# A change to a kernel

A Trainium2 kernel in Tile. Each change is traced through the code before it is run; then its result is given, and at the end why.

## The inputs

From the reference program:

~~~python
D_MODEL = 1024
BATCH = 1
SEQ = 1024
DEPTH = 2
N_MIXERS = 4
N_PER_MIXER = tuple((DEPTH - m + N_MIXERS - 1) // N_MIXERS for m in range(N_MIXERS))
PLE_DIM = 256
ROPE_THETA = 10000.0
EPS = 1e-6
Q_BLOCK = 128
D_FF = (-((-8 * D_MODEL) // 3) + 255) // 256 * 256
GLA_HEADS = 4
GLA_DK = D_MODEL // 2
GLA_DV = D_MODEL
GLA_HK = GLA_DK // GLA_HEADS
GLA_HV = GLA_DV // GLA_HEADS
GLA_RANK = 16
GLA_TAU = 16.0
GLA_CHUNK = 64
GLA_IN = 2 * GLA_DK + 2 * GLA_DV + 2 * GLA_RANK
DIFF_HEAD_DIM = 64
DIFF_HEADS = D_MODEL // (2 * DIFF_HEAD_DIM)
DIFF_IN = 3 * D_MODEL
SSD_D_INNER = 2 * D_MODEL
SSD_HEAD_DIM = 64
SSD_HEADS = SSD_D_INNER // SSD_HEAD_DIM
SSD_GROUPS = 8
SSD_STATE = 128
SSD_CONV = 5
SSD_CHUNK = 128
SSD_CONV_DIM = SSD_D_INNER + 2 * SSD_GROUPS * SSD_STATE
SSD_IN = SSD_D_INNER + SSD_CONV_DIM + 2 * SSD_HEADS
DIL_PAIRS = ((128, 1), (512, 4), (2048, 16))
DIL_GROUPS = len(DIL_PAIRS)
DIL_HEADS = 16
DIL_HEAD_DIM = 64
DIL_IN = 3 * DIL_GROUPS * DIL_WIDTH
~~~

The reference program's inputs, by name, type and shape:

~~~text
x: float32 [1, 1024, 1024]
p: float32 [2, 1, 1024, 256]
norm_mix: float32 [2, 1024]
norm_ffn: float32 [2, 1024]
ffn_w_in: float32 [2, 1024, 5632]
ffn_w_out: float32 [2, 2816, 1024]
ple_norm: float32 [2, 1024]
ple_w_gate: float32 [2, 1024, 1024]
ple_w_proj: float32 [2, 256, 1024]
gla_w_in: float32 [1, 1024, 3104]
gla_w_gate_f: float32 [1, 16, 512]
gla_b_gate_f: float32 [1, 512]
gla_w_gate_b: float32 [1, 16, 512]
gla_b_gate_b: float32 [1, 512]
gla_g_out: float32 [1, 256]
gla_w_out: float32 [1, 1024, 1024]
diff_w_in: float32 [1, 1024, 3072]
diff_g_q: float32 [1, 2, 64]
diff_g_k: float32 [1, 2, 64]
diff_lam_q1: float32 [1, 64]
diff_lam_k1: float32 [1, 64]
diff_lam_q2: float32 [1, 64]
diff_lam_k2: float32 [1, 64]
diff_g_sub: float32 [1, 128]
diff_w_out: float32 [1, 1024, 1024]
ssd_w_in: float32 [0, 1024, 6208]
ssd_conv_w: float32 [0, 5, 4096]
ssd_conv_b: float32 [0, 4096]
ssd_dt_bias_f: float32 [0, 32]
ssd_a_log_f: float32 [0, 32]
ssd_dt_bias_b: float32 [0, 32]
ssd_a_log_b: float32 [0, 32]
ssd_d: float32 [0, 32]
ssd_g_norm: float32 [0, 2048]
ssd_w_out: float32 [0, 2048, 1024]
dil_w_in: float32 [0, 1024, 9216]
dil_g_q: float32 [0, 3, 64]
dil_g_k: float32 [0, 3, 64]
dil_w_out: float32 [0, 1024, 1024]
~~~

## The kernel

This version passes the check below. Parts that the changes do not touch are left out, as marked.

~~~python
import itertools
import math
from contextlib import ExitStack
import concourse.bass as bass
import concourse.tile as tile
from concourse import mybir
from concourse._compat import with_exitstack
F32 = mybir.dt.float32
F32R = mybir.dt.float32r
U32 = mybir.dt.uint32
AF = mybir.ActivationFunctionType
ALU = mybir.AluOpType
AX = mybir.AxisListType
PSUM = bass.MemoryType.PSUM
DRAM = bass.MemoryType.DRAM
P = 128
S = 1024
D = 1024
KT = D // P
NT = S // P
DFF = 2816
NJ = DFF // P
NG = NJ // 2
EPS = 1e-6
GH = 4
GDV = 256
# ... lines 27 to 34 left out
ALL = slice(None)
# ... lines 36 to 41 left out
def f32(ap):
    return ap.bitcast(F32)
def sl(i, n=P):
    return slice(i * n, (i + 1) * n)
def both(pair, *idx):
    return pair[0][idx], pair[1][idx]
# ... lines 48 to 58 left out
):
# ... lines 60 to 62 left out
    const = ctx.enter_context(tc.tile_pool(name="const", bufs=1))
    praw = ctx.enter_context(tc.tile_pool(name="praw", bufs=4))
    pw = ctx.enter_context(tc.tile_pool(name="pw", bufs=6))
    ph = ctx.enter_context(tc.tile_pool(name="ph", bufs=8))
# ... lines 67 to 69 left out
    dram = ctx.enter_context(tc.tile_pool(name="dram", bufs=1, space=DRAM))
# ... lines 71 to 75 left out
    const.tile([P, 24], F32, name="pad0")
# ... lines 77 to 82 left out
    def ptA(name):
        return psA.tile([P, 2, 512], F32, tag="A", name=name)
    def ptB(name):
        return psB.tile([P, 512], F32, tag="B", name=name)
    def ht(name, shape=None):
        return ph.tile([P] + (shape or [D]), F32, tag="h", name=name)
    def rawt(name, shape=None):
        return praw.tile([P] + (shape or [D]), F32, tag="raw", name=name)
    def open_pool(name, side="left"):
        return tc.alloc_tile_pool(name=name, bufs=1, side=side, reuse_waits="tile")
    def hi_lo(src, hi, lo, lo_eng=None):
        nc.scalar.copy(hi, src)
        (lo_eng or nc.vector).tensor_tensor(lo, src, f32(hi), ALU.subtract)
    def load_w(src, shape, name, pair=None, lo_eng=None):
        raw = rawt(name + "_raw", shape)
        nc.sync.dma_start(raw, src)
        pair = pair or tuple(pw.tile([P] + shape, F32R, tag="w", name=f"{name}{i}") for i in range(2))
# ... lines 100 to 105 left out
    def block_t(pool, name, bufs=2):
        return pool.tile([P, 4, D], F32R, tag="x", name=name, bufs=bufs)
    def load_wout(w, pools, bufs, name, engs, lead=1):
        wo, raw = [], {}
        for k in range(-1, KT):
# ... lines 111 to 113 left out
            if k >= 0:
                if k % 4 == 0:
                    blk = [block_t(pools[k // 4], f"{name}{k}{z}", bufs) for z in range(2)]
# ... lines 117 to 119 left out
    def mm3(ps, lhs, rhs, start, stop, **kw):
        (lh, ll), (rh, rl) = lhs, rhs
        nc.tensor.matmul(ps, lh, rl, start=start, stop=False, **kw)
        nc.tensor.matmul(ps, ll, rh, start=False, stop=False, **kw)
        nc.tensor.matmul(ps, lh, rh, start=False, stop=stop, **kw)
# ... lines 125 to 130 left out
        g = const.tile([P, D], F32, tag="grow", name=name)
# ... lines 132 to 150 left out
    def half_tiles(pool, half, name, bufs=2):
# ... lines 152 to 161 left out
    def run(gen):
        last = None
        for last in gen:
# ... lines 165 to 170 left out
    def gla(hx, hx_pool, gain):
        w_in, w_out = gla_w_in[0], gla_w_out[0]
# ... lines 173 to 175 left out
        ob = pool.tile([P, NT, GDV], F32, name="ob")
# ... lines 177 to 191 left out
            c = const.tile([P, D], F32, tag="grow", name="gc")
# ... lines 193 to 201 left out
        class W:
# ... lines 203 to 210 left out
            def split(self, i, eng=nc.gpsimd):
                raw = self.raw.pop(i)
                pools = [(self.pool, self.tag), (self.pool, self.tag) if self.kt == KT else (ph, "h")]
                pair = tuple(z.tile([P, self.nk, self.ncol], F32R, tag=tag, name=f"{self.name}_{i}{j}")
                             for j, (z, tag) in enumerate(pools))
                nc.scalar.copy(pair[0], raw)
                flat = [z.rearrange("p k c -> p (k c)") for z in (pair[1], raw, f32(pair[0]))]
                for c in range(2):
                    eng.tensor_tensor(*(z[:, sl(c, self.nk * self.ncol // 2)] for z in flat), ALU.subtract)
                self.pair[i] = pair
# ... lines 221 to 247 left out
        def ple_proj(w, nm):
            raw, done = {}, None
            def evac(t, ps):
                for n in range(2):
                    r = pool.tile([P, 512], F32, tag="r", name=f"{nm}o{t}{n}", bufs=2)
                    nc.scalar.copy(r, ps[:, n, :])
                    nc.sync.dma_start(pp_dram[0][sl(t), sl(n, 512)], r)
# ... lines 255 to 258 left out
            def split(t):
                pair = pool.tile([P, 2, 2, P], F32R, tag="v", name=f"{nm}h{t}", bufs=7)
                hi_lo(raw[t // 2][:, :, sl(t % 2)], pair[:, 0], pair[:, 1])
                return pair[:, 0], pair[:, 1]
# ... lines 263 to 334 left out
        st = {}
# ... lines 336 to 344 left out
        def gx(h, d, half):
            tmp = st["gt", h, d, half]
            nc.scalar.activation(tmp[:, 0, :], tmp[:, 0, :], AF.Exp, scale=-1.0)
        def gl(h, d):
            for half in range(2):
                tmp = st["gt", h, d, half]
                nc.scalar.activation(tmp[:, 0, :], tmp[:, 0, :], AF.Ln, bias=1.0)
        def gs(h, d, half, eng=nc.gpsimd):
            tmp = st["gt", h, d, half]
# ... lines 354 to 393 left out
        def lo(x):
            qk = st["qk", x]
            nc.vector.tensor_tensor(qk[1], st["ex", x], f32(qk[0]), ALU.subtract)
        def kup(x):
            st["kp", x] = ps = ptB("kups%d_%d_%d" % x)[:, :P]
            nc.tensor.transpose(ps, st["ex", x][:, 1, :], ident)
        def kuh(x):
            pair_t(x, "ku", [P], 2)
            nc.scalar.copy(st["ku", x][0], st["kp", x])
        def kul(x):
            ku = st["ku", x]
            nc.vector.tensor_tensor(ku[1], st.pop(("kp", x)), f32(ku[0]), ALU.subtract)
        def vvh(x):
            pair_t(x, "vv", [GDV], 2)
            nc.scalar.copy(st["vv", x][0], vt[x[0], x[2]])
        def vvl(x):
            vv = st["vv", x]
            nc.vector.tensor_tensor(vv[1], vt[x[0], x[2]], f32(vv[0]), ALU.subtract)
        def sp(x):
            qk = st["qk", x]
            st["sp", x] = ps = ptB("sps%d_%d_%d" % x)[:, :P]
            mm3(ps, both(qk, ALL, 1), both(qk, ALL, 0), True, True)
# ... lines 416 to 421 left out
        def ph_(x):
            if x[1] == 0:
                pair_t(x, "p", [P], 2)
                nc.scalar.copy(st["p", x][0], scores[:, x[2], :])
        def pl(x):
            if x[1] == 0:
                p_ = st["p", x]
                nc.vector.tensor_tensor(p_[1], scores[:, x[2], :], f32(p_[0]), ALU.subtract)
# ... lines 430 to 437 left out
        def up(x):
            if not is_last(x):
                st["up", x] = ps = ptB("ups%d_%d_%d" % x)[:, :GDV]
                mm3(ps, st["ku", x], st["vv", x], True, True)
        def w(x):
# ... lines 443 to 448 left out
            else:
                y = prev(x)
                nc.vector.scalar_tensor_tensor(w_, st["w", y], alpha(y), ps, ALU.mult, ALU.add)
# ... lines 452 to 455 left out
        def sl_(x):
            if not is_last(x):
                s = st["s", x]
                nc.vector.scalar_tensor_tensor(s[1], st["w", x], alpha(x), f32(s[0]), ALU.mult, ALU.subtract)
        def op(x):
# ... lines 461 to 463 left out
            st["o", x] = ps = ptB("ops%d_%d_%d" % x)[:, :GDV]
            if d == 0:
                mm3(ps, st["p", x], st["vv", x], True, is_first(x))
            if not is_first(x):
                mm3(ps, both(st["qk", x], ALL, 0), st["s", prev(x)], d == 1, True)
        def oev(x):
            if x[1] == 1 and not is_first(x):
                nc.scalar.copy(ob[:, x[2], :], st.pop(("o", x)))
        def oad(x):
            h, d, t = x
            if d == 0:
# ... lines 475 to 478 left out
                else:
                    nc.vector.tensor_tensor(o, ob[:, t, :], ps, ALU.add)
        def osq(x):
            h, d, t = x
            if d == 0:
                nc.scalar.activation(ob[:, t, :], st["oo", x], AF.Square, accum_out=rs[:, h, t:t + 1])
        def og(x):
            h, d, t = x
            if d == 0:
                o = st.pop(("oo", x))
                nc.gpsimd.tensor_tensor(o, o, gcon["gout"], ALU.mult)
                nc.sync.dma_start(o_dram[sl(t), sl(h, GDV)], o)
                c = slice(t, t + 1) if h == GH - 1 else ALL
                if t == NT - 1 or h == GH - 1:
                    nc.gpsimd.tensor_scalar(rs[:, h, c], rs[:, h, c], 1.0 / GDV, EPS, ALU.mult, ALU.add)
# ... lines 494 to 499 left out
        def load_z():
            wz["raw"] = raw = rawt("wz_raw", [KT, 32])
            nc.sync.dma_start(raw, w_cols(w_in, 0, KT, 3072, 32))
        def split_z():
            wz["pair"] = pair = tuple(pw.tile([P, KT, P], F32R, tag="w", name=f"wz{i}") for i in range(2))
            all_, high = (z.rearrange("p k (i c) -> p k i c", c=32) for z in pair)
            raw = wz.pop("raw")
            nc.scalar.copy(all_[:, :, 0:3, :], raw.unsqueeze(2).broadcast_to([P, KT, 3, 32]))
            nc.gpsimd.tensor_tensor(all_[:, :, 3, :], raw, f32(all_[:, :, 0, :]), ALU.subtract)
            nc.scalar.copy(high[:, :, 0:3, :], f32(all_[:, :, 0:3, :]))
            nc.vector.tensor_tensor(high[:, :, 3, :], raw, raw, ALU.subtract)
# ... lines 511 to 515 left out
        def LX(t):
            xs[t] = ht(f"x{t}")
# ... lines 518 to 520 left out
        def SQ(t):
            ss = tiny.tile([P, 1], F32, tag="ss", name=f"nx{t}ss")
            nc.scalar.activation(ptA(f"nx{t}sq").rearrange("p a b -> p (a b)"), xs[t], AF.Square, accum_out=ss)
            rst[t] = rstd_of(ss, 1, 1.0 / D, f"nx{t}r")
        def MU(t):
            nc.vector.scalar_tensor_tensor(xs[t], xs[t], rst.pop(t), xs["g"], ALU.mult, ALU.mult)
        def TR(t):
            transpose_t(xs.pop(t), *hx_t(hx, t), f"nx{t}")
        def VM(t):
            if t % 2:
                vps[t // 2] = ptB(f"v0ps{t}").rearrange("p (b f) -> p b f", f=GDV)
            ps = vps[t // 2]
            for k in range(KT):
                mm3(ps[:, t % 2, :], hx_kt(hx, k, t), wv.at(k), k == 0, k == KT - 1)
            if t % 2 == 0:
                v_out(0)(t, ps)
        def ZM(half):
            ps = ptB(f"z{half}")
            for k in range(KT):
                for w, xk in zip(wz["pair"], hx_k(hx, k, half)):
                    nc.tensor.matmul(ps, w[:, k], xk, start=k == 0 and w is wz["pair"][0], stop=k == KT - 1 and w is wz["pair"][1])
            nc.scalar.copy(zT[:, sl(half, 512)], ps)
            low = zT[32:64, sl(half, 512)]
            nc.vector.tensor_tensor(low, ps[32:64, :], f32(low), ALU.subtract)
        def QK(n, half):
            if n not in qkps:
                qkps[n] = ptA(f"{n}0ps")
            for k in range(KT):
                mm3(qkps[n][:, half, :], {"q": wq, "k": wk}[n].at(k), hx_k(hx, k, half), k == 0, k == KT - 1)
            if half == 0:
                t = ht(n + "0T", [2, 512])
                {"q": qT, "k": kT}[n][0] = t.rearrange("p a b -> p (a b)")
                nc.scalar.copy(t, qkps[n])
# ... lines 554 to 560 left out
        def pump(amount):
            nonlocal due
            due += amount
            while due > 0:
                c = next(filler, None)
                if c is None:
# ... lines 567 to 580 left out
        def gate_l(t):
            new = ht if t < 2 else rawt
# ... lines 583 to 585 left out
        def gate_c(t):
            o, r = go.pop(t)
            nc.scalar.activation(r, r, AF.Silu)
            for h in range(GH):
                nc.vector.scalar_tensor_tensor(o[:, h, :], o[:, h, :], rs[:, h, t:t + 1], r[:, h, :], ALU.mult, ALU.mult)
            return o.rearrange("p a b -> p (a b)")
        wgen = load_wout(w_out, (hx_pool, hx_pool), 4, "gwo", (nc.vector, nc.gpsimd, nc.vector, nc.vector), 4)
        tiles = out_tiles(hs, x, wo, gate_l, gate_c, "go")
        calls, tick, LO, LEAD = 0, 0, len(steps), 7
        def core_step(s):
            nonlocal calls, tick
            for name, off in order:
                i = s + off
                if name == "F":
# ... lines 600 to 604 left out
                    if s >= LO:
                        if (tick in (0, LEAD) or tick >= 2 * LEAD and calls == KT + 1) and len(done) < 5:
                            done.extend(t for t in (next(tiles),) if t is not None)
                        tick += 1
                elif name == "W":
# ... lines 610 to 612 left out
                elif name[0] == "g":
# ... lines 614 to 616 left out
                elif 0 <= i < len(steps):
                    core[name](steps[i])
        start_ops = {
            "LX": LX, "GL": GL, "SQ": SQ, "MU": MU, "TR": TR, "VM": VM, "ZM": ZM,
            "wvL": lambda i: wv.load((i,)), "wqL": wq.load, "wkL": wk.load, "zL": load_z, "wgL": load_gates, "CL": load_consts,
            "wvS": lambda i: wv.split(i), "wvV": lambda i: wv.split(i, nc.vector), "wqS": lambda: wq.split(0),
            "wkS": lambda: wk.split(0), "wqV": lambda: wq.split(0, nc.vector), "wkV": lambda: wk.split(0, nc.vector),
# ... lines 624 to 630 left out
        with tc.manual_schedule(engines={E.PE, E.DVE, E.Activation, E.Pool}):
            for token in START.split():
# ... lines 633 to 639 left out
    def out_tiles(hs, h_dram, wo, load, comp, nm):
        src, pair = {}, {}
        for i in range(NT + 2):
            if i == 0:
                load(0)
            if i + 1 < NT:
                load(i + 1)
            if i < NT:
                hs.append(ht(f"{nm}h{i}"))
                nc.sync.dma_start(hs[i], h_dram[sl(i), :])
            if 1 <= i <= NT:
                pair[i - 1] = tuple(pw.tile([P, KT, P], F32R, tag="w", name=f"{nm}t{i}{j}") for j in range(2))
                transpose_t(src.pop(i - 1), pair[i - 1][0], pair[i - 1][1], f"{nm}t{i - 1}")
            if i < NT:
                src[i] = comp(i)
            if i >= 2:
                t = i - 2
                if (t, -1) in mid:
                    mid[t, -1]()
                for n in range(2):
                    ps = ptA(f"{nm}{t}{n}")[:, 0, :]
                    for k in range(KT):
                        mm3(ps, both(pair[t], ALL, k), both(wo[k], ALL, sl(n, 512)), k == 0, k == KT - 1)
                        if k % 2:
                            yield None
                    nc.vector.tensor_tensor(hs[t][:, sl(n, 512)], hs[t][:, sl(n, 512)], ps, ALU.add)
                    if (t, n) in mid:
                        mid[t, n]()
            yield i - 2
# ... lines 669 to 675 stand in the diff
        lo_half, hi_half = sl(0, 512), sl(1, 512)
        st = {}
        def nsq(t):
            nc.sync.dma_start(h_mid[sl(t), :], hs[t])
            if dbg is not None:
                nc.sync.dma_start(dbg[3 * layer, sl(t), :], hs[t])
            junk = pw.tile([P, D], F32, tag="w", name=f"nf{layer}{t}sq")
            ss = tiny.tile([P, 1], F32, tag="ss", name=f"nf{layer}{t}ss")
            nc.scalar.activation(junk, hs[t], AF.Square, accum_out=ss)
            st["r", t] = rstd_of(ss, 1, 1.0 / D, f"nf{layer}{t}r")
            st["xn", t] = junk if t == NT - 1 else hs[t]
        def nmul(t):
            nc.vector.scalar_tensor_tensor(st["xn", t], hs[t], st.pop(("r", t)), g, ALU.mult, ALU.mult)
            hs[t] = st.pop(("xn", t))
        def turn(src, t, i):
            ps = ptB(f"nf{layer}{t}t{i}").rearrange("p (k t) -> p k t", t=P)
            for k in range(4):
                nc.tensor.transpose(ps[:, k, :], src[:, sl(k)], ident)
            return ps
        def put(p, src, t, lo_eng=None):
            c = t // 2
            hi_lo(src.rearrange("p (k t) -> p k t", t=P) if len(src.shape) == 2 else src,
                  T[p][:, :, sl(c)], T[p][:, :, sl(4 + c)], lo_eng)
        def flat(ps):
            return ps.rearrange("p k t -> p (k t)")
        def put_x(t):
            if t % 2 == 0:
                for i, p in enumerate((1, 2)):
                    ps = turn(hs[t][:, sl(i, 512)], t, i)
                    put(p, ps, t)
                    nc.scalar.copy(hs[t][:, sl(i, 512)], flat(ps))
                return
            e, o = hs[t - 1], hs[t]
            a, b = (turn(o[:, sl(i, 512)], t, i) for i in range(2))
            t2 = pw.tile([P, 512], F32, tag="w", name=f"nf{layer}{t}t2")
            nc.scalar.copy(o[:, hi_half], flat(b))
            nc.vector.tensor_tensor(e[:, lo_half], flat(a), e[:, lo_half], ALU.subtract)
            nc.vector.tensor_tensor(o[:, lo_half], o[:, hi_half], flat(a), ALU.subtract)
            nc.vector.tensor_tensor(t2, o[:, hi_half], e[:, lo_half], ALU.subtract)
            nc.gpsimd.tensor_tensor(e[:, hi_half], e[:, hi_half], t2, ALU.subtract)
            put(6, t2, t)
            put(7, o[:, lo_half], t)
        def put_y(p, t):
            src, eng = {5: (hs[t][:, lo_half], nc.vector), 4: (hs[t][:, hi_half], nc.vector),
                        3: (hs[t + 1][:, hi_half], nc.vector if t == NT - 2 else nc.gpsimd)}[p]
            put(p, src, t, eng)
        def load_a(u, i):
            c0 = (u % 2) * DFF + (u // 2) * 256
            st["raw", u, i] = r = rawt(f"f{layer}_{u}a{i}", [4, 256])
            nc.sync.dma_start(r, w_cols(w_in, 4 * i, 4, c0, 256))
        def a_of(u, p):
            r0, r1 = st["raw", u, 0], st["raw", u, 1]
            if p in (5, 6):
                return st["tmp", u][p - 5].rearrange("p (k c) -> p k c", c=P)
# ... lines 730 to 736 stand in the diff
            s1, s2 = a_of(u, 5), a_of(u, 6)
            a11, a21, a22 = a_of(u, 1), a_of(u, 7), a_of(u, 4)
            nc.gpsimd.tensor_tensor(s1, a21, a22, ALU.add)
            nc.gpsimd.tensor_tensor(s2, s1, a11, ALU.subtract)
            nc.gpsimd.tensor_tensor(a21, a11, a21, ALU.subtract)
        def sums_a2(u):
            a12 = a_of(u, 2)
            nc.gpsimd.tensor_tensor(a12, a12, a_of(u, 6), ALU.subtract)
# ... lines 745 to 803 stand in the diff
            if p == 1 and u < NJ - 1:
                for i in range(2):
                    load_a(u + 1, i)
            if ("tmp", u) not in st and p in (5, 6, 7):
                sums_a(u)
            split_a(u, p)
            if p == 2:
                st["a12", u] = True
# ... lines 812 to 843 stand in the diff
                sub(b(6), b(3), b(5))
            elif p == 6:
                sub(b(4), b(2), b(6))
            elif p == 3:
                sub(b(7), b(3), b(7))
        def out_step(n):
            g, p, j = osteps[n]
            last = j == chunks[g][1] - 1
            if j == 0 and p == 1:
                st["X"] = [z[:, i, :] for z in [ptA(f"f{layer}o{g}x{i}") for i in range(2)] for i in range(2)]
                st["Y"] = [ptB(f"f{layer}o{g}y{i}") for i in range(4)]
# ... lines 855 to 876 stand in the diff
                nc.sync.dma_start(out_h[t], h_mid[sl(t), :])
        with tc.manual_schedule(engines={E.PE, E.DVE, E.Activation, E.Pool}):
            at = {"mul": 0, "put": 0}
            def advance(t, n):
                if n < 0:
                    while at["mul"] < t:
                        nmul(at["mul"])
                        at["mul"] += 1
                else:
                    behind = t - at["put"]
                    for _ in range(behind if n == 1 or t == NT - 1 else behind > 1):
                        if at["put"] < at["mul"]:
                            put_x(at["put"])
                            at["put"] += 1
                    if (t, n) == (NT - 1, 0):
                        for i in range(3):
                            prepare(i)
            for t in range(1, NT):
                for n in (-1, 0, 1):
                    mid[t, n] = lambda t=t, n=n: advance(t, n)
            for t in tiles:
                if t is None or t < 0:
                    continue
                if t == NT - 2:
                    for i in range(2):
                        load_a(0, i)
                nsq(t)
            T.update((p, block_t(hx_pools[i % len(hx_pools)], f"f{layer}T{p}", bufs)) for i, p in enumerate((5, 3, 4)))
            st["cr"] = block_t(hx_pools[-1], f"f{layer}cr", bufs).bitcast(F32)
            n = 0
            ready = 3
            for z in seq:
                if z == "M":
                    nmul(NT - 1)
                elif z == "X":
                    put_x(NT - 1)
                elif len(z) == 3:
                    put_y(*z[1:])
                else:
# ... lines 916 to 951 stand in the diff
                    early(0, out_h)
                if g == len(chunks) - 1 and (p, j) == (2, 1):
                    early(1, out_h)
            for _ in later:
                pass
            pool.release()
        return [out_h[t] for t in range(NT)]
    TILES = (0, 2, 4, 6, 1, 3, 5, 7)
    PLACE = {t: i for i, t in enumerate(TILES)}
    def ple_weights(layer, pools, bufs):
        blk = [block_t(pools[i % len(pools)], f"pg{layer}{i}", bufs) for i in range(4)]
        wgt = []
        def load():
# ... lines 965 to 976 stand in the diff
        def __init__(self, layer, g, wgt):
            self.layer, self.g, self.wgt, self.st = layer, g, wgt, {}
        def sq(self, t):
            nm = f"pn{self.layer}{t}"
            xn = pw.tile([P, D], F32, tag="w", name=nm + "xn")
            ss = tiny.tile([P, 1], F32, tag="ss", name=nm + "ss")
            nc.scalar.activation(xn, self.hs[t], AF.Square, accum_out=ss)
            self.st["xn", t] = xn, rstd_of(ss, 1, 1.0 / D, nm + "r")
        def mul(self, t):
            norm_mul(*self.st["xn", t], self.hs[t], self.g)
        def tr(self, t):
            nm = f"pn{self.layer}{t}"
            self.st["pair", t] = pair = tuple(pw.tile([P, KT, P], F32R, tag="w", name=f"{nm}{i}") for i in range(2))
            transpose_t(self.st.pop(("xn", t))[0], *pair, nm)
        def load(self, t):
            if t < NT:
                self.st["pp", t] = pp = self.scr.tile([P, D], F32, tag="pp", name=f"pl{self.layer}{t}pp", bufs=2)
                nc.sync.dma_start(pp, pp_dram[self.layer][sl(t), :])
        def gate(self, t, n, w=512):
            pair = self.st["pair", t]
            self.st["g", t, n] = ps = ptA(f"pl{self.layer}{t}g{n}")[:, 0, 0:w]
            for k in range(KT):
                mm3(ps, both(pair, ALL, k), both(self.wgt[k], ALL, sl(n, w)), k == 0, k == KT - 1)
        def add(self, t, n, w=512):
            sig = self.scr.tile([P, 512], F32, tag="sig", name=f"pl{self.layer}{t}s{n}", bufs=2)[:, 0:w]
            nc.scalar.activation(sig, self.st.pop(("g", t, n)), AF.Sigmoid)
            pp, h = (z[:, sl(n, w)] for z in (self.st["pp", t], self.hs[t]))
            nc.vector.tensor_tensor(sig, sig, pp, ALU.mult)
            nc.vector.tensor_tensor(h, h, sig, ALU.add)
        def nsq(self, t):
            nm = f"nd{t}"
            last = PLACE[t] == NT - 1
            junk = (pw if last else praw).tile([P, D], F32, tag="w" if last else "raw", name=nm + "sq")
            ss = tiny.tile([P, 1], F32, tag="ss", name=nm + "ss")
            nc.scalar.activation(junk, self.hs[t], AF.Square, accum_out=ss)
            self.st["nx", t] = self.hs[t] if 4 <= PLACE[t] < NT - 1 else junk, rstd_of(ss, 1, 1.0 / D, nm + "r")
# ... lines 1013 to 1016 left out
    class Values:
        def __init__(self):
            self.raws, self.wv = {}, {}
            self.dram = dram.tile([S, D], F32, name="v_dram")
        def load(self, b, i):
            if b < 4:
                self.raws[b, i] = r = rawt(f"dwv{b}{i}_raw", [4, 256])
                nc.sync.dma_start(r, w_cols(diff_w_in[0], 4 * i, 4, 2 * D + b * 256, 256))
        def split(self, b, i):
            if b < 4:
                self.wv[b, i] = tuple(ht(f"dwv{b}{i}{j}", [4, 256]) for j in range(2))
                hi_lo(self.raws.pop((b, i)), *(w.bitcast(F32R) for w in self.wv[b, i]))
        def blocks(self, hx, between):
            for b in range(4):
                for half in range(2):
                    ps = ptA(f"dv{b}{half}").rearrange("p a (b f) -> p (a b) f", f=256)
                    for i in range(4):
                        for k in range(KT):
                            w = tuple(w.bitcast(F32R)[:, k % 4] for w in self.wv[b, k // 4])
                            mm3(ps[:, i, :], hx_kt(hx, k, 4 * half + i), w, k == 0, k == KT - 1)
# ... lines 1037 to 1040 left out
                        if i == 2:
                            self.split(b + 1, half)
# ... lines 1043 to 1046 left out
                    v = pw.tile([P, 4, 256], F32, tag="w", name=f"dvo{b}{half}")
                    nc.scalar.copy(v, ps)
                    nc.sync.dma_start(self.dram[:, sl(b, 256)].rearrange("(k s p) f -> s p k f", s=2, p=P)[half], v)
                    yield
    def diff(hx, hx_pools, h_dram, val, between):
        w_in, w_out = diff_w_in[0], diff_w_out[0]
        pool = open_pool("diff")
        o_dram = dram.tile([S, D], F32, name="od_dram")
        gd = const.tile([P, D], F32, tag="grow", name="gd")
# ... lines 1056 to 1059 left out
        lam = rawt("lam", [6, 64])
        for i, a in enumerate((diff_lam_q1, diff_lam_q2, diff_lam_k1, diff_lam_k2)):
            nc.sync.dma_start(lam[:, i, :], a[0].partition_broadcast(P))
        def constants():
            nc.vector.tensor_scalar(gqk[:, 0:128], gqk[:, 0:128], ATT_SCALE, None, ALU.mult)
            nc.vector.tensor_scalar(gsub, gsub, 1.0 - LAMBDA_INIT, None, ALU.mult)
            nc.vector.tensor_tensor(lam[:, 4:6, :], lam[:, 0:2, :], lam[:, 2:4, :], ALU.mult)
            nc.vector.tensor_reduce(ls, lam[:, 4:6, :], AX.X, ALU.add)
            nc.scalar.activation(ls, ls, AF.Exp)
            nc.vector.tensor_tensor(neglam, ls[:, 1:2], ls[:, 0:1], ALU.subtract)
            nc.vector.tensor_scalar(neglam, neglam, -LAMBDA_INIT, None, ALU.add)
        N = DH * NT
        DRAIN = 0
        wq, wv, kst, qs, vs, st = {}, {}, {}, {}, {}, {}
# ... lines 1074 to 1076 left out
        def load_v(h):
            if h < DH:
                raws["h", h] = r = rawt(f"dv{h}_raw", [NT, P])
                nc.sync.dma_start(r, val.dram[:, sl(h)].rearrange("(k p) f -> p k f", p=P))
        def split_v(h):
            if h < DH:
                vs[h] = tuple(pw.tile([P, NT, P], F32R, tag="w", name=f"dv{h}{j}") for j in range(2))
                nc.scalar.copy(vs[h][0], raws["h", h])
        def lo_v(h, part):
            c = sl(part, 4)
            nc.vector.tensor_tensor(vs[h][1][:, c], raws["h", h][:, c], f32(vs[h][0][:, c]), ALU.subtract)
        def load_raw(hh, i):
            if hh < DH:
                raws[hh, i] = r = rawt(f"dqk{hh}{i}_raw", [4, 256])
                nc.sync.dma_start(r[:, :, 0:P], w_cols(w_in, 4 * i, 4, hh * P, P))
                nc.sync.dma_start(r[:, :, P:256], w_cols(w_in, 4 * i, 4, D + hh * P, P))
        def split_hi(hh, i):
            if hh < DH:
                src, tag = (ph, "h") if hh % 2 else (pw, "w")
                pair = tuple(src.tile([P, 4, 256], F32R, tag=tag, name=f"dw{hh}{i}{j}") for j in range(2))
                wq[hh, i] = pair
                nc.scalar.copy(pair[0], raws[hh, i])
        def split_lo(hh, i, eng, part=None):
            if hh < DH:
                pair, raw = wq[hh, i], raws[hh, i]
                c = ALL if part is None else sl(part, 2)
                eng.tensor_tensor(pair[1][:, c], raw[:, c], f32(pair[0][:, c]), ALU.subtract)
        def qkt(i, c):
            h, t = divmod(i, NT)
            ps = ptA(f"da{i}s{c}")
# ... lines 1107 to 1116 left out
        def ex(i, c):
            m, l = st["mx", i]
            st["e", i, c] = e = ht(f"da{i}e{c}", [2, 512])
            nc.scalar.activation(e, st.pop(("s", i, c)), AF.Exp, bias=m[:, c:c + 1], accum_out=l[:, c:c + 1])
        def coef(i):
# ... lines 1122 to 1125 left out
            nc.vector.scalar_tensor_tensor(cf, l[:, 0:1], neglam, r[:, 1:2], ALU.mult, ALU.mult)
            st["r", i], st["cf", i] = r, cf
        def d(i):
            e = st["e", i, 0]
            (nc.gpsimd if i >= N - DRAIN else nc.vector).scalar_tensor_tensor(e, st.pop(("e", i, 1)), st.pop(("cf", i)), e, ALU.mult, ALU.add)
        def T(i, j):
            e = st["e", i, 0].rearrange("p a b -> p (a b)")
            st["t", i, j] = ps = ptB(f"da{i}tp{j}").rearrange("p (k t) -> p k t", t=P)
            for k in range(4):
                nc.tensor.transpose(ps[:, k, :], e[:, sl(j * 4 + k)], ident)
        def hi(i, j):
# ... lines 1137 to 1139 left out
            nc.scalar.copy(st["dt", m][0][:, sl(j, 4), q, :], st["t", i, j])
        def lo(i, j):
            m, q = divmod(i, 2)
            dt = st["dt", m]
            nc.vector.tensor_tensor(dt[1][:, sl(j, 4), q, :], st.pop(("t", i, j)), f32(dt[0][:, sl(j, 4), q, :]),
                                    ALU.subtract)
        def AV(m):
            h = 2 * m // NT
            dt = st.pop(("dt", m))
            st["av", m] = av = ptB(f"da{m}av")
            for k in range(KT):
                mm3(av[:, 0:256], both(vs[h], ALL, k), tuple(z[:, k].rearrange("p a t -> p (a t)") for z in dt),
                    k == 0, k == KT - 1)
        def oc(m):
            st["oT", m] = oT = pool.tile([P, 2, P], F32, tag="oT", name=f"da{m}oT")
            nc.scalar.copy(oT, st.pop(("av", m))[:, 0:256].rearrange("p (a t) -> p a t", t=P))
        def ob(m):
            oT = st["oT", m]
            st["ob", m] = ps = ptB(f"da{m}ob").rearrange("p (a t) -> p a t", t=P)
            for j in range(2):
                nc.tensor.transpose(ps[:, j, :], oT[:, j, :], ident)
        def ocp(m):
            nc.scalar.copy(st["oT", m], st.pop(("ob", m))[:, 0:2, :])
# ... lines 1163 to 1169 left out
        def orr(m):
            st["rr", m] = rr = rstd_of(st.pop(("ss", m)), 2, 1.0 / P, f"da{m}rr")
            for j in range(2):
                nc.gpsimd.tensor_tensor(rr[:, j:j + 1], rr[:, j:j + 1], st.pop(("r", 2 * m + j))[:, 0:1], ALU.mult)
        def out_(m):
            h, t = divmod(2 * m, NT)
            oT, o, rr = (st.pop((z, m)) for z in ("oT", "o", "rr"))
            for j in range(2):
                nc.vector.scalar_tensor_tensor(o[:, j, :], oT[:, j, :], rr[:, j:j + 1], gsub, ALU.mult, ALU.mult)
            nc.sync.dma_start(o_dram[t * P:(t + 2) * P, sl(h)].rearrange("(j p) f -> p j f", p=P), o)
        def pmm(u):
            h, t = divmod(u, NT)
            st["dp", u] = ps = ptB(f"dp{u}")
            for k in range(KT):
                mm3(ps[:, 0:256], hx_kt(hx, k, PLACE[t]), both(wq[h, k // 4], ALL, k % 4), k == 0, k == KT - 1)
            st["rope", u] = rope = pool.tile([P, 2, 64], F32, tag="rope", name=f"rope{u}", bufs=2)
            nc.sync.dma_start(rope, c_rope[t])
        def sq(u):
            ps = st.pop(("dp", u))[:, 0:256]
            tmp = rawt(f"dp{u}tmp", [4, 256])
            st["p", u] = tmp
            nc.scalar.copy(tmp[:, 1, :], ps)
            nc.scalar.activation(tmp[:, 0, :], ps, AF.Square)
        def red(u):
            st["ss4", u] = ss = tiny.tile([P, 4], F32, tag="ss4", name=f"dp{u}ss")
            nc.vector.tensor_reduce(ss, g4(st["p", u][:, 0, :]), AX.X, ALU.add)
        def rstd(u):
            st["r4", u] = rstd_of(st.pop(("ss4", u)), 4, 1.0 / 64, f"dp{u}r")
        def n(u):
            qk = g4(st["p", u][:, 1, :])
            nc.vector.tensor_tensor(qk, qk, st.pop(("r4", u)).unsqueeze(2).broadcast_to([P, 4, 64]), ALU.mult)
        def g(u):
            qk = st["p", u][:, 1, :]
            nc.gpsimd.tensor_tensor(qk, qk, gqk, ALU.mult)
        def ab(u):
            tmp, rope = st["p", u], st.pop(("rope", u))
            qk, a, b = tmp[:, 1, :], tmp[:, 2, :], tmp[:, 3, :]
            nc.gpsimd.tensor_tensor(g4(a), g4(qk), rope[:, 0:1, :].broadcast_to([P, 4, 64]), ALU.mult)
            for s in range(2):
                nc.gpsimd.tensor_tensor(sw(b)[:, :, s, :], sw(qk)[:, :, 1 - s, :],
                                        rope[:, 1:2, sl(s, 32)].broadcast_to([P, 4, 32]), ALU.mult)
        def add(u):
            tmp = st["p", u]
            nc.gpsimd.tensor_tensor(tmp[:, 2, :], tmp[:, 2, :], tmp[:, 3, :], ALU.add)
        def hlh(u):
# ... lines 1215 to 1218 left out
            nc.scalar.copy(qq[:, :, 0:64], a[:, 0:2, :])
            nc.scalar.copy(kk[:, :, 0:64], a[:, 2:4, :])
            nc.scalar.copy(kk[:, :, 128:192], a[:, 2:4, :])
            st["hl", u] = (qq, kk)
        def hll(u):
            a = g4(st.pop(("p", u))[:, 2, :])
            for i, z in enumerate(st["hl", u]):
                nc.gpsimd.tensor_tensor(z[:, :, 64:128], a[:, 2 * i:2 * i + 2, :], f32(z[:, :, 0:64]), ALU.subtract)
        def tkm(u):
            kk = st["hl", u][1]
            st["tk", u] = tk = ptB(f"dp{u}tk").bitcast(F32R).rearrange("p (c t) -> p c t", t=P)
# ... lines 1230 to 1232 left out
        def tqm(u):
            qq = st["hl", u][0]
            st["tq", u] = tq = ptB(f"dp{u}tq").bitcast(F32R).rearrange("p (c t) -> p c t", t=P)
            for c in range(2):
                nc.tensor.transpose(tq[:, c, :], qq[:, c, :], identr)
        def tkc(u):
# ... lines 1239 to 1241 left out
            nc.scalar.copy(kst[h][:, :, sl(t)], f32(st.pop(("tk", u))))
        def tqc(u):
            qs[u] = pool.tile([P, 2, P], F32R, tag="q", name=f"dq{u}", bufs=9)
            nc.scalar.copy(qs[u], f32(st.pop(("tq", u))[:, 0:2, :]))
        stages = {"S0": lambda i: qkt(i, 0), "S1": lambda i: qkt(i, 1), "max0": lambda i: mx(i, 0), "max1": lambda i: mx(i, 1),
                  "exp0": lambda i: ex(i, 0), "exp1": lambda i: ex(i, 1), "coef": coef, "d": d,
                  "T0": lambda i: T(i, 0), "T1": lambda i: T(i, 1), "hi0": lambda i: hi(i, 0), "hi1": lambda i: hi(i, 1),
                  "lo0": lambda i: lo(i, 0), "lo1": lambda i: lo(i, 1),
                  "AV": AV, "oc": oc, "ob": ob, "ocp": ocp, "sq2": sq2, "orr": orr, "out": out_,
# ... lines 1251 to 1312 left out
        def ple_proj():
# ... lines 1314 to 1322 left out
            def split(i):
                pair = pw.tile([P, 2, 2, 256], F32R, tag="w", name=f"pp1h{i}")
                hi_lo(pr.pop(i), pair[:, 0], pair[:, 1], nc.gpsimd)
                return pair[:, 0], pair[:, 1]
# ... lines 1327 to 1376 left out
    hs, tiles = gla(hx, hx_pool, norm_mix[0])
    h_dram = dram.tile([S, D], F32, name="h_dram")
    for layer in range(2):
# ... lines 1380 to 1382 left out
        def ple_pool():
            wgt, gen = ple_weights(layer, pools, 4 // len(pools))
# ... lines 1385 to 1403 left out
        dst = h_dram if layer == 0 else out
# ... lines 1405 to 1409 left out
        with tc.manual_schedule(engines={E.PE, E.DVE, E.Activation, E.Pool}):
# ... lines 1411 to 1415 left out
            for i, t in enumerate(TILES):
                last, nxt = layer == 1 and i == NT - 1, i + 1 < NT
# ... lines 1418 to 1497 left out
~~~

## The check

Each version is built for the chip and then run in the instruction-level simulator with its race detector on. The run must end, and the outputs must be finite and agree with the reference within bounds. A version can fail by a data race, a semaphore race, a deadlock, NaN or inf, wrong values, a read of memory that it has not written, or a refusal by the build. The simulator fills memory that was never written with NaN and refuses most reads of bytes that still belong to an earlier tile. Tile gives a tile its slot at its first write; tiles of one tag take their slots in the order in which the code first writes them, while other ready work may be reordered; a deadlock over slots is found when the kernel is built.

## Change 1, to the kernel above

~~~diff
--- before.py
+++ after.py
@@ -669,7 +669,7 @@
     def ffn(layer, hs, tiles, g, hx_pools, bufs, next_pool, early):
         w_in, w_out = ffn_w_in[layer], ffn_w_out[layer]
         h_mid = dram.tile([S, D], F32, name=f"h_mid{layer}")
-        a_dram = dram.tile([8, NG, P, 512], F32, name=f"a_dram{layer}")
+        a_dram = dram.tile([8, NG, P, 2, 512], F32, name=f"a_dram{layer}")
         E = mybir.EngineType
         pool = open_pool(f"fx{layer}")
         T = {p: block_t(pool, f"f{layer}T{p}", 4) for p in (1, 2, 7, 6)}
@@ -730,7 +730,9 @@
             return {1: r0[:, :, 0:P], 7: r0[:, :, P:256], 2: r1[:, :, 0:P], 3: r1[:, :, 0:P], 4: r1[:, :, P:256]}[p]
         def sums_a(u):
             if u == 0:
-                st["tmp", u] = [st["cr"][:, 3 - i, hi_half] for i in range(2)]
+                st["tmp", u] = [st["cr"][:, 3, z] for z in (lo_half, hi_half)]
+            elif u == 1:
+                st["tmp", u] = [st["cr"][:, 2, hi_half], st["cr"][:, 1, lo_half]]
             else:
                 tmp = ht(f"f{layer}_{u}s", [2, 512])
                 st["tmp", u] = [tmp[:, i, :] for i in range(2)]
@@ -745,59 +747,71 @@
         def split_a(u, p):
             src = a_of(u, p)
             st["a", u, p] = w = pw.tile([P, 2, 4, P], F32R, tag="w", name=f"f{layer}_{u}w{p}")
-            hi_lo(src, w[:, 0], w[:, 1], nc.gpsimd if p in (4, 5) else nc.vector)
+            hi_lo(src, w[:, 0], w[:, 1])
         def prod(u, p):
-            nm = f"f{layer}_{u}ps{p}"
-            st["ps", u, p] = ps = ptB(nm) if p in (2, 7, 3) else ptA(nm)[:, 0, :]
+            bank = {2: "Z", 5: "Y", 3: "Y"}.get(p, "X")
+            if p in (1, 2, 5):
+                nm = f"f{layer}_{u}ps{p}"
+                st[bank, u] = ptA(nm)[:, 0, :] if p == 1 else ptB(nm)
+            ps = st[bank, u]
             w = st.pop(("a", u, p))
             for k in range(4):
-                mm3(ps, (w[:, 0, k], w[:, 1, k]), (T[p][:, k, lo_half], T[p][:, k, hi_half]), k == 0, k == 3)
+                mm3(ps, (w[:, 0, k], w[:, 1, k]), (T[p][:, k, lo_half], T[p][:, k, hi_half]), k == 0 and p in (1, 2, 5), k == 3,
+                    skip_group_check=True)
         def evac(u, p):
-            c11, c22, c21, c12 = (st["cr"][:, 2 * (u % 2) + i // 2, sl(i % 2, 512)] for i in range(4))
-            ps = st.pop(("ps", u, p))
-            if p == 1:
-                nc.scalar.copy(c11, ps)
-                return
-            if u < 2 and p == 2:
-                nc.vector.tensor_tensor(c21, c11, ps, ALU.add)
-                return
-            for dst, src in {6: ((c22, c11),), 7: ((c21, c22),), 5: ((c12, c22), (c22, c21)), 2: ((c11, c11),),
-                             3: ((c12, c12),), 4: ((c21, c21),)}[p]:
-                nc.vector.tensor_tensor(dst, src, ps, ALU.add)
-            if u < 2 and p == 6:
-                nc.scalar.copy(c11, c21)
-            jp, i = u // 2, {3: 0, 4: 1}.get(p)
-            if i is None:
-                return
+            u1, u2, u5 = (st["cr"].rearrange("p a (b c) -> p (a b) c", c=512)[:, 3 * (u % 2) + i, :] for i in range(3))
+            X, Y, Z = (st.get((b, u)) for b in "XYZ")
+            jp = u // 2
+            if p in (1, 6, 5):
+                nc.scalar.copy(*{1: (u1, X), 6: (u2, X), 5: (u5, Y)}[p])
+                if p != 5 or u > 1:
+                    return
+            if u < 2 and p in (7, 5):
+                if p == 7:
+                    return
+            i, z, part, ps = {2: (0, 0, u1, Z), 7: (1, 1, u5, X), 5: (1, 1, u5, X), 3: (0, 1, u2, Y), 4: (1, 0, None, X)}[p]
             if u % 2 == 0:
+                if ("sil", jp, i) not in st:
+                    st["sil", jp, i] = ht(f"f{layer}_{jp}sil{i}", [2, 512])
+                sil = st["sil", jp, i][:, z, :]
+                if part is not None:
+                    nc.vector.tensor_tensor(sil, part, ps, ALU.add)
+                nc.scalar.activation(sil, ps if part is None else sil, AF.Silu)
+            else:
+                sil = st["sil", jp, i][:, z, :]
+                if part is not None:
+                    nc.vector.tensor_tensor(part, part, ps, ALU.add)
+                nc.vector.tensor_tensor(sil, sil, ps if part is None else part, ALU.mult)
+                if p == 4:
+                    later_o.extend(sums_o(jp))
+        later_o = []
+        def sums_o(jp):
+            (x21, x11), (x22, x12) = ((z[:, 0, :], z[:, 1, :]) for z in (st.pop(("sil", jp, i)) for i in range(2)))
+            tmp = {}
+            def sums(i):
                 if i == 0:
-                    st["sil", jp] = [ht(f"f{layer}_{jp}sil{z}", [2, 512]) for z in range(2)]
-                sil = st["sil", jp][i]
-                for z, c in enumerate(((c11, c12), (c21, c22))[i]):
-                    nc.scalar.activation(sil[:, z, :], c, AF.Silu)
-            else:
-                sil = st["sil", jp][i]
-                for z, c in enumerate(((c11, c12), (c21, c22))[i]):
-                    nc.gpsimd.tensor_tensor(sil[:, z, :], sil[:, z, :], c, ALU.mult)
-                if i == 1:
-                    sums_o(jp)
-        def sums_o(jp):
-            (x21, x11), (x22, x12) = (both((z[:, 0, :], z[:, 1, :]), ALL) for z in st.pop(("sil", jp)))
-            s1, s2 = (z for z in ht(f"f{layer}_{jp}o", [2, 512]).rearrange("p a b -> a p b"))
-            s4 = ht(f"f{layer}_{jp}o4", [512])
-            for p, z in ((1, x11), (2, x12), (4, x22)):
-                nc.sync.dma_start(a_dram[p, jp], z)
-            for p, dst, a, op, b in ((5, s1, x21, ALU.add, x22), (6, s2, s1, ALU.subtract, x11),
-                                     (7, x21, x11, ALU.subtract, x21), (3, s4, x12, ALU.subtract, s2)):
-                nc.gpsimd.tensor_tensor(dst, a, b, op)
-                nc.sync.dma_start(a_dram[p, jp], dst)
+                    s12 = ht(f"f{layer}_{jp}o", [2, 512])
+                    tmp["s1"], tmp["s2"] = s12[:, 0, :], s12[:, 1, :]
+                    nc.vector.tensor_tensor(tmp["s1"], x21, x22, ALU.add)
+                elif i == 1:
+                    nc.vector.tensor_tensor(x21, x11, x21, ALU.subtract)
+                elif i == 2:
+                    nc.vector.tensor_tensor(tmp["s2"], tmp["s1"], x11, ALU.subtract)
+                else:
+                    nc.vector.tensor_tensor(x12, x12, tmp["s2"], ALU.subtract)
+            def split(p):
+                src = {1: x11, 7: x21, 2: x12, 4: x22, 3: x12}.get(p)
+                pair = ht(f"f{layer}_{jp}o{p}", [2, 512]).bitcast(F32R)
+                hi_lo(tmp["s1" if p == 5 else "s2"] if src is None else src, pair[:, 0, :], pair[:, 1, :])
+                nc.sync.dma_start(a_dram[p, jp], f32(pair))
+            return [lambda f=f, i=i: f(i) for f, i in ((sums, 0), (sums, 1), (split, 1), (sums, 2), (split, 7), (split, 2), (split, 4),
+                                                       (sums, 3), (split, 5), (split, 6), (split, 3))]
         Y = lambda *pt: [("y",) + z for z in pt]
         seq = [(0, 1), "M", (0, 2), "X", (1, 1), *Y((5, 0)), (1, 2), *Y((5, 2), (3, 0), (4, 0)), (0, 6),
-               *Y((5, 4), (3, 2)), (0, 7), *Y((5, 6), (3, 4), (4, 2)), (1, 6), *Y((3, 6), (4, 4)), (1, 7), *Y((4, 6)),
-               (0, 5), (0, 3), (0, 4),
-               (1, 5), (1, 3), (1, 4)]
+               *Y((5, 4), (3, 2)), (1, 6), *Y((5, 6), (3, 4), (4, 2)), (0, 7), *Y((3, 6), (4, 4)), (1, 7), *Y((4, 6)),
+               (0, 5), (1, 5), (0, 3), (1, 3), (0, 4), (1, 4)]
         for u in range(2, NJ):
-            seq += [(u, p) for p in (1, 2, 6, 7, 5, 3, 4)]
+            seq += [(u, p) for p in (1, 2, 6, 5, 7, 3, 4)]
         prods = [z for z in seq if len(z) == 2]
         def prepare(n):
             u, p = prods[n]
@@ -812,32 +826,33 @@
             if ("a12", u) in st and ("tmp", u) in st:
                 del st["a12", u]
                 sums_a2(u)
-        chunks = ((0, 4), (4, 4), (8, 3))
+        chunks = ((0, 6), (6, 5))
         osteps = [(g, p, j) for g, (_, c) in enumerate(chunks)
                   for p in ((1, 5, 6, 3, 7, 4, 2) if g == len(chunks) - 1 else (1, 5, 6, 3, 7, 2, 4)) for j in range(c)]
         out_h = {}
         def open_out():
-            for i, z in enumerate(("b1", "b2", "t", "ar")):
-                st[z] = pool.tile([P, 4, D], F32, tag="x", name=f"f{layer}{z}", bufs=4)
+            for i in range(4):
+                st["blk", i] = pool.tile([P, 4, D], F32, tag="x", name=f"f{layer}blk{i}", bufs=4)
+        def b_row(i, j):
+            return st["blk", i][:, j, :] if j < 4 else st["blk", 2][:, 2 * i + j - 4, :]
         def load_b(g, i):
             jp, c = chunks[g]
             for j in range(c):
-                nc.sync.dma_start(st[("b1", "b2")[i]][:, j, :], w_out[sl(2 * (jp + j) + i), :])
-        def half(z, i):
-            return st[z].rearrange("p a (b c) -> p (a b) c", c=512)[:, i, :]
+                nc.sync.dma_start(b_row(i, j), w_out[sl(2 * (jp + j) + i), :])
         def b_of(p, j):
-            return {1: st["b1"][:, j, lo_half], 7: st["b1"][:, j, hi_half], 2: st["b2"][:, j, lo_half],
-                    3: st["b2"][:, j, hi_half]}.get(p, half("t", j))
-        def load_ar(n):
+            if p in (1, 7, 2, 3):
+                return b_row(p in (2, 3), j)[:, hi_half if p in (7, 3) else lo_half]
+            return st["blk", 3].rearrange("p a (b c) -> p (a b) c", c=512)[:, j, :]
+        def load_a_pair(n):
             g, p, j = osteps[n]
-            nc.sync.dma_start(half("ar", n % 4), a_dram[p, chunks[g][0] + j])
+            st["oa", n] = a = praw.tile([P, 2, 512], F32R, tag="raw", name=f"f{layer}o{n}a")
+            nc.sync.dma_start(f32(a), a_dram[p, chunks[g][0] + j])
         def split_o(n):
             g, p, j = osteps[n]
             b = lambda q: b_of(q, j)
-            sub = lambda dst, x, y: nc.gpsimd.tensor_tensor(dst, x, y, ALU.subtract)
-            st["o", n] = pair = [pw.tile([P, 2, 512], F32R, tag="w", name=f"f{layer}o{n}{z}") for z in "ab"]
-            for src, z in ((half("ar", n % 4), pair[0]), (b(p), pair[1])):
-                hi_lo(src, z[:, 0, :], z[:, 1, :])
+            sub = lambda dst, x, y: nc.vector.tensor_tensor(dst, x, y, ALU.subtract)
+            st["ob", n] = z = pw.tile([P, 2, 512], F32R, tag="w", name=f"f{layer}o{n}b")
+            hi_lo(b(p), z[:, 0, :], z[:, 1, :])
             if p == 1:
                 sub(b(5), b(7), b(1))
             elif p == 5:
@@ -855,22 +870,14 @@
             if j == 0 and p == 2 and g == len(chunks) - 1:
                 st["Y"] = [z[:, i, :] for z in [ptA(f"f{layer}o{g}z{i}") for i in range(2)] for i in range(2)]
             acc = st["X" if p in (1, 6, 7, 4) else "Y"]
-            a, b = st.pop(("o", n))
+            a, b = st.pop(("oa", n)), st.pop(("ob", n))
             for r in range(4):
                 mm3(acc[r], (a[:, 0, sl(r)], a[:, 1, sl(r)]), (b[:, 0, :], b[:, 1, :]), j == 0 and p in (1, 5, 2), last,
                     skip_group_check=True)
-            if not last:
-                return
-            for r in range(4):
-                h = {1: (1, 0), 2: (1, 0), 5: (0, 1), 7: (0, 1), 6: (1, 1), 3: (1, 1), 4: (0, 0)}[p]
-                h = out_h[2 * r + h[0]][:, sl(h[1], 512)]
-                if p in (2, 3, 4):
+                if last:
+                    h = {1: (1, 0), 2: (1, 0), 5: (0, 1), 7: (0, 1), 6: (1, 1), 3: (1, 1), 4: (0, 0)}[p]
+                    h = out_h[2 * r + h[0]][:, sl(h[1], 512)]
                     nc.vector.tensor_tensor(h, h, acc[r], ALU.add)
-                else:
-                    st["u"] = u = (st.get("u", -1) + 1) % 8
-                    u = half(("t", "ar")[u // 4], 4 + u % 4)
-                    nc.scalar.copy(u, acc[r])
-                    nc.gpsimd.tensor_tensor(h, h, u, ALU.add)
         def load_h():
             for t in range(NT):
                 out_h[t] = ht(f"f{layer}h{t}")
@@ -916,36 +923,37 @@
                     while ready < min(n + (4 if n < 6 else 5), len(prods)):
                         prepare(ready)
                         ready += 1
-                    if n == len(prods) - 4:
+                    if n == len(prods) - 5:
                         open_out()
                         load_b(0, 0)
-                        for q in range(4):
-                            load_ar(q)
+                        load_b(0, 1)
+                        for q in range(3):
+                            load_a_pair(q)
                     if n == len(prods) - 3:
-                        load_b(0, 1)
                         split_o(0)
-                    if n == len(prods) - 1:
+                    if n == len(prods) - 2:
                         split_o(1)
                     prod(*z)
                     u, p = z
-                    if p != 2 or u < 2:
-                        evac(u, p)
-                    if p == 6 and u >= 2:
-                        evac(u, 2)
+                    evac(u, p)
+                    if later_o:
+                        later_o.pop(0)()
                     n += 1
             mid.clear()
             load_h()
             later = next_pool()
             for n, (g, p, j) in enumerate(osteps):
-                if n + 4 < len(osteps):
-                    load_ar(n + 4)
+                if later_o:
+                    later_o.pop(0)()
+                if n + 3 < len(osteps):
+                    load_a_pair(n + 3)
                 if n + 2 < len(osteps):
                     split_o(n + 2)
                     if osteps[n + 2][1:] == (2, 0) and g + 1 < len(chunks):
                         load_b(g + 1, 0)
                     if osteps[n + 2][1:] == (4, 0) and g + 1 < len(chunks):
                         load_b(g + 1, 1)
-                if n >= 8 and n % 4 == 0:
+                if n >= 14 and n % 4 == 0:
                     next(later, None)
                 out_step(n)
                 if g == len(chunks) - 1 and (p, j) == (4, chunks[g][1] - 1):
@@ -965,12 +973,12 @@
             raw = {}
             for i in range(KT + 1):
                 if i < KT:
-                    raw[i] = rawt(f"pw{layer}{i}_raw")
+                    raw[i] = pw.tile([P, D], F32, tag="w", name=f"pw{layer}{i}_raw")
                     nc.sync.dma_start(raw[i], ple_w_gate[layer][sl(i), :])
                 k = i - 1
                 if k >= 0:
                     wgt.append(both(blk[2 * (k // 4):2 * (k // 4) + 2], ALL, k % 4))
-                    hi_lo(raw.pop(k), *wgt[k], nc.gpsimd)
+                    hi_lo(raw.pop(k), *wgt[k])
                 yield
         return wgt, load()
     class Ple:
~~~

### Trace

1. The hunks, in order.
- `a_dram` becomes `[8, NG, P, 2, 512]`: a hi/lo pair per product.
- `sums_a`: `tmp` sits in `cr` halves 6, 7 for u=0 and halves 5, 2 for u=1.
- `split_a` puts its low part on VectorE. `prod` accumulates in PSUM: X (tag A) takes p=1,6,7,4, Y (tag B) p=5,3, Z (tag B) p=2. `evac` is rewritten. `sums_o` returns 11 deferred calls for `later_o`, using tag "h". `seq` is reordered.
- `chunks` becomes (0,6),(6,5), with four `blk` tiles on tag "x". `load_a_pair` uses tag "raw"; `split_o` takes one "w" tile.
- `out_step` adds `acc[r]` straight into `out_h` on VectorE.
- Main loops: `open_out` at n=149, `split_o` at 151 and 152, one `later_o` call per step in both loops.
- `ple_weights`: raw tiles move to tag "w".

2. Do the sums match? X holds P1, then P1+P6, +P7, +P4.
- p=2 gives `u1`+Z = P1+P2 in `sil[0][:,0]`.
- p=3 gives `u2`+Y = P1+P6+P5+P3 in `sil[0][:,1]`.
- p=7 gives `u5`+X = P5+P1+P6+P7 in `sil[1][:,1]`; order 6,5,7 writes `u5` first.
- p=4 gives X = P1+P6+P7+P4 in `sil[1][:,0]`.

These are the old c11, c12, c22, c21. For u<2, p=7 returns early and p=5 copies `u5` and then adds X, which already holds P7. `start` is set only at `k == 0 and p in (1, 2, 5)`, each on its own tile. The Trainium skill's "PSUM — Partial Sum Buffer" says that the last-matmul flag leaves the written-bits set and that a synchronised read mid-group is allowed, so p=6 adds onto P1.

3. Does `tmp` for u=1 collide with a `u5`? Half 2 is `u5` of u=0 and s2 of u=1. `sums_a(1)`, `split_a(1, 6)` and `sums_a2(1)` run in `prepare(5)` at n=2, while `evac(0, 5)` writes half 2 at n=8. Half 5 (s1) is last read in `prepare(9)` at n=6, and `evac(1, 5)` writes it at n=9. All reads precede the overwrites.

4. Operands. The new VectorE adds and multiplies take at most one PSUM input (`part, ps`, `sil, ps`, `h, acc[r]`). No GpSimd instruction touches PSUM. `b_row(True, j)` finds key `("blk", 1)`; rows j=4,5 go to `blk` 2 rows 0,1 (i=0) and 2,3 (i=1). `blk` 3 uses halves 0 to 5 of 8. `nc.sync.dma_start(f32(a), ...)` is float32 on both sides, so it does not cast. Whether a float32r matmul operand may be filled this way, the Trainium skill does not say.

5. Tag "x" at the end. There are 154 products; u=21 runs p=1,2,6,5,7,3,4 at n=147 to 153. `blk` 0, 2, 1 are written by DMA and need the slots of T1, T2, T6, free after n=147, 148, 149. `blk` 3 is first written by `sub(b(5), b(7), b(1))` at n=151, issued before `prod(21, 7)`, which frees T7. That product needs only `split_a(21, 7)` and the copy in `evac(21, 6)`, both issued earlier. VectorE stalls and then proceeds.

6. Tag "raw", 4 slots. At n=149 `ready` reaches 154, so every split of raw 21 is issued before the three `load_a_pair` calls; the third gets its slot after those splits. In the out loop tiles n to n+3 are live, exactly four.

7. Tag "h", 8 slots, first trips. `sil(0,0)` is now written at n=1. `nmul(7)` ("M") precedes it and moves `hs[7]` to the "w" tile `junk`, which leaves seven `hs` tiles plus one `sil`: eight. `sil(0,1)` comes at n=8, after the last `put_y`. On a middle trip, 11 calls drain within the 14 products of the next jp. Two old `sil`, `s12`, `tmp`, two new `sil` and a pair make seven, and each pair is freed by its own DMA.

8. Tag "h", last trip. `evac(21, 4)` at n=153 runs `later_o.extend(sums_o(10))`, and one call is popped: `sums(0)`, which writes `s12`. Live tiles are `sil(10,0)`, `sil(10,1)` and `s12`, with ten calls pending. Next comes `load_h()`: `out_h[t] = ht(...)` and `nc.sync.dma_start(out_h[t], h_mid[sl(t), :])` for t=0..7. Five slots are free at best, so `out_h[0..4]` are placed and `out_h[5..7]` need the three live tiles released.

9. Can those three be released?
- Out step 0 pops `sums(1)`, which works in place.
- Step 1 pops `split(1)`: `pair = ht(...)`, whose first write `nc.scalar.copy(hi, src)` reads `x11` in `sil(10,0)`.
- `sil(10,0)` is also read by `split(7)`, `sil(10,1)` by `split(2)`, `split(4)`, `split(3)`, and `s12` by `split(5)`, `split(6)`. Every one of those reads writes a new "h" tile.

Tiles of one tag are first written in code order, so the pair of `split(1)` comes after `out_h[7]`. `out_h[5]` waits for a release, each possible release waits for a pair, and each pair waits behind `out_h[7]`. `out_h[0..4]` cannot free a slot either: their last adds come in chunk 1, whose j=4 step reads `a_dram[p, 10]`, written only by `split`. In the old code `sums_o` ran whole inside `evac`, so all its "h" writes came before `load_h`; the deferral removes that order. The cycle is closed.

10. Remaining places. The map from p to the `out_h` half is unchanged, and each `acc[r]` is added after its last `mm3`. `a_dram[p, 10]` is first loaded for out step 46, issued at n=43, after the splits at n≤9 in code order. `ple_weights` keeps two raw tiles on tag "w" beside three `ob` tiles, five of six slots. The body of `next_pool` and the PSUM pool sizes are left out.

11. Weighing. The slot cycle of steps 8 and 9 holds on every schedule, already in layer 0, and rests on printed lines: `bufs=8`, eight `out_h` tiles and seven pairs written after them. It is met when Tile schedules the kernel, before any simulation. The float32r fill of step 4 is only an open possibility and ranks below it. The forecast is a deadlock over tag "h", found at build.

Verdict before the run: it deadlocks (chance of passing: 4 in 100).

### Result

The version deadlocked.

~~~text
DeadlockException: Deadlock detected!
Tile gd_12164 (needed by I-12165, InstDMACopy from kernel.py::1065) is waiting for a slot of tag 'grow' of pool 'const' (bufs=1); all of that tag's slots are held by gp0_9857.
Tile f0h5_9847 (needed by I-9848, InstDMACopy from kernel.py::884) is waiting for a slot of tag 'h' of pool 'ph' (bufs=8); all of that tag's slots are held by f0_10o_9835, f0_10sil0_9577, f0_10sil1_9637, f0h0_9837, f0h1_9839, f0h2_9841, f0h3_9843, f0h4_9845.
Tile f0o7a_9951 (needed by I-9952, InstDMACopy from kernel.py::849) is waiting for a slot of tag 'raw' of pool 'praw' (bufs=4); all of that tag's slots are held by f0o3a_9860, f0o4a_9888, f0o5a_9907, f0o6a_9929.
If the tiles on a line above must be live at the same time, raise bufs= for their tag or give some of them another tag.
  line 1502, in kernel: with _tile.TileContext(nc) as tc:
~~~

## Trying a fix

Step 9 of the trace found this. In the message, f0h5 waits for tag 'h' (bufs=8), held by f0_10o, f0_10sil0, f0_10sil1 and f0h0 to f0h4. The waits of f0o7a on 'raw' and gd on 'grow' likely follow from that stall. The pairs must precede load_h.

~~~diff
--- before.py
+++ after.py
@@ -940,10 +940,10 @@
                         later_o.pop(0)()
                     n += 1
+            while later_o:
+                later_o.pop(0)()
             mid.clear()
             load_h()
             later = next_pool()
             for n, (g, p, j) in enumerate(osteps):
-                if later_o:
-                    later_o.pop(0)()
                 if n + 3 < len(osteps):
                     load_a_pair(n + 3)
~~~

The ten pending calls now run before load_h, so the seven pairs come before f0h0. Two sil tiles, s12 and a pair fit in eight slots, and each pair leaves through its own DMA, so every out_h tile gets a slot. The other deferrals stay. A second fault may be hidden: the float32r fill by DMA, or the raw tiles of ple_weights beside three ob tiles in the six slots of tag 'w'. Both look sound, so a pass is likelier than not. Chance of passing: 76 in 100.

The patched version passed the check.

The run confirms the cure in the check, though the patched version was not run on a chip. The loop before `load_h()` issues the ten pending calls, so all seven pairs precede `out_h[0]`. It gives up the deferral of those ten calls into the out steps; the deferral inside the product loop stays. The tie of the "raw" and "grow" waits to the stall was a guess that partly rests on left-out lines.

## Why change 1 failed

The rule comes from the check's description: tiles of one tag are first written in the order in which the code writes them. An instruction that still has to make the first write of a new tile of a full tag therefore cannot be the one that frees a slot for an earlier tile of that tag. Before the change, `sums_o` ran whole inside `evac`, so its "h" writes stood ahead of `load_h()`.

On a chip. The build stops while the instructions are being ordered, so no program exists and nothing reaches a chip.

The trace in hindsight. Steps 8 and 9 decided it, and both hold: the tiles live at the end of the product loop, and the pairs that stand behind `out_h[7]`. Step 4's doubt over filling a float32r operand through `f32(a)` is settled for the build and the simulator, since the patched version keeps that line and passes. Step 10 noted the body of `next_pool` as left out.

To carry over. When work that allocates tiles is deferred into a queue, count the tag's live tiles where the loop ends and check whether the calls still pending need a new slot of that tag behind allocations that fill the pool.
